# A change to a kernel

A Trainium2 kernel in Tile. Each change is traced through the code before it is run; then its result is given, and at the end why.

## The inputs

From the reference program:

~~~python
D_MODEL = 1024
BATCH = 1
SEQ = 256
DEPTH = 2
POOL_WINDOWS = (2, 4, 8, 16)
POOL_GROUPS = len(POOL_WINDOWS)
POOL_GROUP_DIM = D_MODEL // POOL_GROUPS
POOL_WIDTH = POOL_GROUPS * POOL_GROUP_DIM
ATTN_GROUPS = ((128, 1), (512, 4), (2048, 16))
HEADS_PER_GROUP = 4
N_HEADS = HEADS_PER_GROUP * len(ATTN_GROUPS)
HEAD_DIM = D_MODEL // 8
ATTN_WIDTH = N_HEADS * HEAD_DIM
ATTN_OUT = HEADS_PER_GROUP * HEAD_DIM
Q_BLOCK = 64
NEG_INF = -1e30
N_BUCKETS = 32
MAX_DISTANCE = 1024
D_FF = ((8 * D_MODEL // 3 + 255) // 256) * 256
CONV_WIDTH = 3
EPS = 1e-6
SPLITS = [int(s) for s in np.cumsum([POOL_WIDTH, ATTN_WIDTH, ATTN_WIDTH, ATTN_WIDTH, D_MODEL])]
IN_WIDTH = POOL_WIDTH + 3 * ATTN_WIDTH + 2 * D_MODEL
kernel_name = "hybrid_pool_dilated_attn_convffn_encoder"
_drawn_inputs = setup_inputs
def setup_inputs(seed: int = 0) -> dict:
    key = jax.random.key(seed)
    ks = jax.random.split(key, 16)
    f32 = jnp.float32
    def nrm(k, shape, scale):
        return jax.random.normal(k, shape, f32) * scale
    return {
        "x": nrm(ks[0], (BATCH, SEQ, D_MODEL), 1.0),
        "w_in": nrm(ks[1], (DEPTH, D_MODEL, IN_WIDTH), D_MODEL ** -0.5),
        "w_pool": nrm(ks[2], (DEPTH, POOL_GROUPS, POOL_GROUP_DIM, POOL_GROUP_DIM), POOL_GROUP_DIM ** -0.5),
        "pool_scale": 1.0 + nrm(ks[3], (DEPTH, POOL_WIDTH), 0.02),
        "w_a": nrm(ks[4], (DEPTH, POOL_WIDTH, D_MODEL), POOL_WIDTH ** -0.5),
        "w_b": nrm(ks[5], (DEPTH, ATTN_OUT, D_MODEL), ATTN_OUT ** -0.5),
        "w_o": nrm(ks[6], (DEPTH, D_MODEL, D_MODEL), D_MODEL ** -0.5),
        "norm1": 1.0 + nrm(ks[7], (DEPTH, D_MODEL), 0.02),
        "norm2": 1.0 + nrm(ks[8], (DEPTH, D_MODEL), 0.02),
        "w_up": nrm(ks[9], (DEPTH, D_MODEL, 2 * D_FF), D_MODEL ** -0.5),
        "conv_w": nrm(ks[10], (DEPTH, CONV_WIDTH, D_FF), CONV_WIDTH ** -0.5),
        "conv_b": nrm(ks[11], (DEPTH, D_FF), 0.01),
        "w_down": nrm(ks[12], (DEPTH, D_FF, D_MODEL), D_FF ** -0.5),
        "rel_bias": nrm(ks[13], (N_BUCKETS, N_HEADS), 0.2),
        "norm_f": 1.0 + nrm(ks[14], (D_MODEL,), 0.02),
    }
def setup_inputs(seed=0):
    import zlib
    import numpy as np
    out = dict(_drawn_inputs(seed))
    spreads = {}
    factors = {'pool_scale': 4.464,
     'norm1': 3.899,
     'norm2': 2.82,
     'conv_b': 8.0,
     'rel_bias': 3.55,
     'norm_f': 2.887}
    for name, (base, spread) in spreads.items():
        noise = np.random.default_rng([zlib.crc32(name.encode()), seed]).standard_normal(out[name].shape)
        drawn = base * np.exp(spread * noise) if base else spread * noise
        out[name] = __import__('jax').numpy.asarray(drawn.astype(out[name].dtype))
    for name, factor in factors.items():
        out[name] = (out[name] * factor).astype(out[name].dtype)
    return out
~~~

## The kernel

This version passes the check below. Parts that the changes do not touch are left out, as marked.

~~~python
from contextlib import ExitStack
import numpy as np
import concourse.bass as bass
import concourse.tile as tile
from concourse import mybir
from concourse._compat import with_exitstack
from concourse.masks import make_identity
F32 = mybir.dt.float32
F32R = mybir.dt.float32r
AF = mybir.ActivationFunctionType
ALU = mybir.AluOpType
AX = mybir.AxisListType
P = 128
D = 1024
S = 256
DEPTH = 2
KD = D // P
HD = 128
HPG = 4
NG = 3
NH = HPG * NG
AW = NH * HD
DFF = 2816
NF = DFF // P
EPS = 1e-6
NEG = -(2.0**100)
WINDOWS = (2, 4, 8, 16)
PAD = 8
C_Q, C_K, C_V, C_GP, C_GA = 1024, 1024 + AW, 1024 + 2 * AW, 1024 + 3 * AW, 2048 + 3 * AW
NT = 5
WARM = (5, 1, 2, 1)
PAIRS = (0, 1)
POOLED = {11: 0, 13: 1, 16: 2, 19: 3}
ORDER = "a0 g0 v0 a1 g1 a2 g2 a3 g3 a4 g4 r5 d0 d1 d2 d3 d4"
RING = 16
TWOS = (16, 20, 24, 28, 32, 36, 39, 43, 47, 51, 55)
VISITS = {
    "score": ((0, 1), (2, 3), (7, 8), (9, 10)), "expo": (2, 4, 9, 11), "norm": (3, 5, 10, 12),
    "turn": (4, 6, 11, 13), "parts": (12, 13, 19, 20), "weigh": (13, 14, 20, 21),
}
HALVES = (slice(0, 512), slice(512, D))
SEGMENTS = (HALVES, (slice(0, 512), slice(512, 768), slice(768, D)))
def _buckets(rel):
    n = -rel
    ret = (n < 0).astype(np.int32) * 16
    n = np.abs(n)
    large = 8 + (np.log(np.maximum(n, 1) / 8) / np.log(1024 / 8) * 8).astype(np.int32)
    large = np.minimum(large, 15)
    return (ret + np.where(n < 8, n, large)).astype(np.int32)
def _bias_table():
    t = np.zeros((33, NT, 256), np.float32)
    delta = np.arange(255) - 127
    for n, (e, dil) in enumerate(
        ((2 * delta, 1), (2 * delta + 1, 1), (2 * delta - 1, 1), (2 * delta, 4), (2 * delta, 16))
    ):
        valid = (e % dil == 0) & (np.abs(e) <= 64 * dil)
        b = _buckets(e)
        j = np.nonzero(valid)[0]
        t[b[j], n, j] = 1.0
        t[32, n, np.nonzero(~valid)[0]] = NEG
        t[32, n, 255] = NEG
    return np.roll(t[:, :, ::-1], -1, axis=2).reshape(33, NT * 256)
def _edge_table():
    rows = []
    for w in WINDOWS:
        h = w // 2
        left = [w / (i + h) for i in range(h)]
        right = [w / (S - i + h) for i in range(S - h + 1, S)]
        rows.append(left + right + [1.0] * (16 - w + 1))
    return np.asarray(rows, np.float32).reshape(1, 64)
class Weights:
    RAW, BUFS, LOOK = 3, 5, 3
    def __init__(self, tc, pool, idle):
        self.tc, self.nc, self.pool, self.idle = tc, tc.nc, pool, idle
        self.loads, self.pieces = [], []
        self.n_loaded, self.n_split, self.n_got = 0, 0, 0
        self.raw, self.split = {}, {}
        self.live = set()
        self.behind, self.n_behind = (), 0
        self.n_scaled, self.gains = 0, None
        self.due = 0
    def add(self, src, shape, cuts, tag=None):
        n = len(self.loads)
        self.loads.append((src, shape, tag))
        return [(n, cut, c_shape) for cut, c_shape in cuts]
    def use(self, pieces, slots=()):
        slots = list(slots) + [None] * len(pieces)
        self.pieces += [p + (slot,) for p, slot in zip(pieces, slots)]
    def load(self, upto):
        while self.n_loaded < min(upto, len(self.loads)):
            src, shape, tag = self.loads[self.n_loaded]
            name = f"raw{self.n_loaded}"
            if tag is None:
                t = self.pool.tile([P, *shape], F32, tag="raw", bufs=self.RAW, name=name)
            else:
                t = self.idle.tile([P, *shape], F32, tag=tag, name=name)
            parts = [(t[:, :, j], one) for j, one in enumerate(src)] if type(src) is tuple else [(t, src)]
            for out, one in parts:
                self.nc.sync.dma_start(out=out, in_=one)
            self.raw[self.n_loaded] = t
            self.n_loaded += 1
    def load_by(self, n):
        src, shape, tag = self.loads[self.n_loaded]
        t = self.pool.tile([P, *shape], F32, tag="raw", bufs=self.RAW, name=f"raw{self.n_loaded}")
        self.raw[self.n_loaded] = t
        self.n_loaded += 1
        step = shape[0] // n
        for c in range(0, shape[0], step):
            self.nc.sync.dma_start(out=t[:, c : c + step], in_=src[:, c : c + step])
            yield
    def queue_behind(self, insts, n):
        self.behind, self.n_behind = insts, self.n_split + n
    def _split(self, upto):
        nc = self.nc
        self.load(self.due)
        first = self.n_split
        while self.n_split < len(self.pieces):
            i = self.n_split
            n, cut, shape, slot = self.pieces[i]
            if i >= upto and (slot is None or i >= max(upto, first + 2) or i >= upto + 4 or i < 4):
                break
            if slot is None and len(self.live) == self.BUFS:
                break
            self.load(n + 1)
            with ExitStack() as queued:
                if i < self.n_behind:
                    for inst in self.behind:
                        queued.enter_context(self.tc.issue_after(inst.ins))
                for part in self.open_next():
                    for make in part:
                        make()
            self.due = n + self.RAW
    def open_next(self):
        nc, i = self.nc, self.n_split
        n, cut, shape, slot = self.pieces[i]
        if slot is None:
            self.live.add(i)
            h, l = (
                self.pool.tile([P, *shape], F32R, tag=tag, bufs=self.BUFS, name=f"{tag}{i}")
                for tag in ("wh", "wl")
            )
        else:
            tag, part, of = (*slot, 0, 1)[:3]
            if part == 0:
                self.shared = self.idle.tile([P, of, 2, *shape], F32R, tag=tag, name=f"{tag}{i}")
            h, l = self.shared[:, part, 0], self.shared[:, part, 1]
        src = cut(self.raw[n])
        self.split[i] = (h, l)
        self.n_split += 1
        if i >= self.n_scaled:
            return [(
                lambda: nc.scalar.copy(out=h, in_=src),
                lambda: nc.vector.tensor_sub(out=l, in0=src, in1=h.bitcast(F32)),
            )]
        def scaled(j):
            k = (i * shape[0] + j) % KD
            g = self.gains[:, k : k + 1]
            return (
                lambda: nc.scalar.activation(h[:, j], src[:, j], AF.Copy, scale=g),
                lambda: nc.vector.scalar_tensor_tensor(
                    out=l[:, j], in0=src[:, j], scalar=g, in1=h[:, j].bitcast(F32),
                    op0=ALU.mult, op1=ALU.subtract,
                ),
            )
        return [scaled(j) for j in range(shape[0])]
    def get(self, look=LOOK):
        i = self.n_got
        self.n_got += 1
        self._split(i + 1 + look)
        return i, self.split[i]
    def ahead(self, n):
        self._split(self.n_got + n)
    def free(self, i):
        self.live.discard(i)
@with_exitstack
def encoder(ctx, tc, x, w_in, w_pool, pool_scale, w_a, w_b, w_o, norm1, norm2, w_up, conv_w,
            conv_b, w_down, rel_bias, norm_f, onehot, edges, out):
    nc = tc.nc
    const = ctx.enter_context(tc.tile_pool(name="const", bufs=1))
    wpool = ctx.enter_context(tc.tile_pool(name="weights", bufs=1))
    big = ctx.enter_context(tc.tile_pool(name="big", bufs=1))
    sm = ctx.enter_context(tc.tile_pool(name="small", bufs=2))
    acc = ctx.enter_context(tc.tile_pool(name="acc", bufs=4, space=bass.MemoryType.PSUM))
    mmp = ctx.enter_context(tc.tile_pool(name="mmp", bufs=4, space=bass.MemoryType.PSUM))
    dram = ctx.enter_context(tc.tile_pool(name="dram", bufs=1, space=bass.MemoryType.DRAM))
    W = Weights(tc, wpool, big)
    def cols(w, c0):
        src = w[:, c0 : c0 + 256].rearrange("(k p) c -> p k c", p=P)
        return W.add(
            src, (8, 256), [((lambda t, j=j: t[:, :, j * P : (j + 1) * P]), (8, P)) for j in (0, 1)]
        )
    def rows(w, r0, n=2, c0=0, width=1024, tag=None, pieces=2):
        src = w[r0 : r0 + n * P, c0 : c0 + width].rearrange("(k p) c -> p k c", p=P)
        h = n // pieces
        return W.add(
            src, (n, width), [((lambda t, j=j: t[:, j * h : (j + 1) * h, :]), (h, width)) for j in range(pieces)],
            tag,
        )
    for l in range(DEPTH):
        for g in range(2):
            c0 = C_V + g * 512
            slots = (("m2", 0, 2), ("m2", 1, 2), ("ybig",), ("at2",)) if g == 0 else ()
            for j in range(l > 0 and g == 0, 2):
                tag = "k1" if l == 0 and g == 1 and j == 0 else None
                W.use(rows(w_in[l], j * 512, 4, c0, 512, tag), slots[2 * j : 2 * j + 2])
        if l == 0:
            W.n_scaled = len(W.pieces)
        def half_of(w, c0, half, n):
            for j in range(n):
                W.use(rows(w, j * 512, 4, c0 + half.start, 512))
# ... lines 211 to 234 left out
        slots = (("v1",), ("ybig",), ("at2",))
# ... lines 236 to 260 left out
    h = const.tile([P, 2, D], F32, name="h")
    xv = x[0].rearrange("(m t) d -> m t d", t=2)
    def gain(src):
        g = sm.tile([P, 2 * D], F32, tag="gain", bufs=1, name="gain")[:, 0:D]
        nc.sync.dma_start(out=g, in_=src.partition_broadcast(P))
        return g
    ident = const.tile([P, P], F32, name="ident")
    mhalf = const.tile([P, 1], F32, name="mhalf")
    gcol = const.tile([P, KD], F32, name="gcol")
    def begin():
        rows8 = sm.tile([KD, P], F32, tag="gain", bufs=1, name="grows")
        nc.scalar.dma_start(out=rows8, in_=norm1[0].rearrange("(k p) -> k p", p=P))
        first, second = W.load_by(4), W.load_by(2)
        def part_of_x(t, n):
            nc.sync.dma_start(out=h[:, t, HALVES[n]], in_=xv[:, t, HALVES[n]])
        part_of_x(0, 0)
        next(first)
# ... lines 278 to 285 left out
        ones = sm.tile([P, P], F32, tag="s", name="ones")
# ... lines 287 to 289 left out
        ps = mmp.tile([P, P], F32, tag="mm", name="gain_ps")
# ... lines 291 to 293 left out
        ps = mmp.tile([P, P], F32, tag="mm", name="warm_ps")
        warm(ps, ones, WARM[1])
        return lambda n: warm(ps, ones, n)
    def warm(ps, a, n):
        for _ in range(n):
            nc.tensor.matmul(ps, a, a, start=True, stop=True)
    prm = const.tile([P, DEPTH, 96], F32, name="prm")
    hps = const.tile([P, DEPTH, 8], F32, name="hps")
    edge = const.tile([P, 4, 16], F32, name="edge")
    def load_params():
        nc.sync.dma_start(out=edge.rearrange("p a b -> p (a b)"), in_=edges[0].partition_broadcast(P))
        for l in range(DEPTH):
            rowst = sm.tile([96, P], F32, tag="s", name="prow")
            nc.sync.dma_start(out=rowst[0:66, :], in_=conv_w[l].rearrange("w (f p) -> (w f) p", p=P))
            nc.sync.dma_start(out=rowst[66:88, :], in_=conv_b[l].rearrange("(f p) -> f p", p=P))
            nc.sync.dma_start(out=rowst[88:96, :], in_=pool_scale[l].rearrange("(f p) -> f p", p=P))
            pt = mmp.tile([P, 512], F32, tag="mm", name="prm_ps")
            nc.tensor.transpose(pt[:, :96], rowst, ident[:96, :96])
            nc.vector.tensor_copy(prm[:, l, :], pt[:, :96])
            nc.vector.tensor_scalar_mul(hps[:, l, :], prm[:, l, 88:96], 0.5)
    bt = const.tile([P, HPG, NT * P], F32, name="bt")
    def load_bias():
        oh = big.tile([P, NT * 256], F32, tag="ybig", name="onehot_sb")
        nc.gpsimd.memset(oh, 0.0)
        rb = sm.tile([P, P], F32, tag="s", name="rb")
        nc.gpsimd.memset(rb, 0.0)
        for r in (0, 64):
            nc.sync.dma_start(out=oh[r : r + 33, :], in_=onehot)
            for g in range(NG):
                cc = slice(32 * g, 32 * g + HPG)
                nc.sync.dma_start(out=rb[r : r + 32, cc], in_=rel_bias[:, g * HPG : (g + 1) * HPG])
        for g in range(NG):
            nc.gpsimd.memset(rb[32:33, 32 * g : 32 * g + HPG], 1.0)
        rr = big.tile([P, P], F32R, tag="xn", name="rr")
# ... lines 328 to 331 left out
        ohr = big.tile([P, NT * 256], F32R, tag="m2", name="onehot_r")
        nc.scalar.copy(out=ohr, in_=oh)
        return rr, ohr
    def build_bias(rr, ohr):
        fsb = big.tile([96, NT * 256], F32, tag="q1", name="fsb")
        for c0, groups in ((0, (0, 0)), (512, (0, 1)), (1024, (2,))):
            width = 256 * len(groups)
            ps = acc.tile([P, 512], F32, tag="acc", name="f_ps")
# ... lines 340 to 345 left out
        fd = dram.tile([1, HPG * NT * 256], F32, name="fd")
# ... lines 347 to 353 left out
    def bias_of(t, hh):
        b = bt[:, hh, P - 1 :] if t else bt[:, hh, 2 * P - 1 :]
        (pstep, pn), _ = b.ap
        return bass.AP(b.tensor, b.offset, [[pstep, pn], [(2, 3)[t] * P, 2], [P, 2], [-1, P]])
    class Norm:
        def __init__(self, fin, ahead=None):
            self.fin, self.ahead = fin, ahead
            self.xn = big.tile([P, 2, D], F32, tag="xn", name="xn")
            self.ss = [sm.tile([P, 4], F32, tag="ss", name="ss") for _ in range(2)]
        def add(self, t, n, cc, ps=None):
            ss = self.ss[t]
            if ps is not None:
                nc.vector.tensor_add(out=h[:, t, cc], in0=ps, in1=h[:, t, cc])
            junk = sm.tile([P, 512], F32, tag="s", name="junk")
            nc.scalar.activation(
                junk[:, 0 : cc.stop - cc.start], h[:, t, cc], AF.Square, scale=D**-0.5,
                accum_out=ss[:, n : n + 1],
            )
            if self.ahead is not None:
                nc.vector.tensor_mul(out=self.xn[:, t, cc], in0=h[:, t, cc], in1=self.ahead[:, cc])
            if n == 0:
                nc.gpsimd.tensor_scalar_add(ss[:, 3:4], ss[:, 0:1], EPS)
            else:
                nc.gpsimd.tensor_add(out=ss[:, 3:4], in0=ss[:, 3:4], in1=ss[:, n : n + 1])
            if cc.stop == D:
                r = sm.tile([P, 1], F32, tag="rstd", name="rstd")
                nc.gpsimd.tensor_tensor(out=r, in0=ss[:, 3:4], in1=mhalf, op=ALU.pow)
                return lambda: self.fin(t, r, self.xn[:, t, :])
            return None
    def to_channels(x2, psum, g):
        tag = "acc" if psum is acc else "mm"
        def fin(t, r, xn):
# ... lines 386 to 391 left out
            for n in range(2):
                pt = psum.tile([P, 4, P], F32, tag=tag, name="xt_ps")
# ... lines 394 to 407 left out
    def store(t, r, xn):
        ov = out[0].rearrange("(m t) d -> m t d", t=2)
        nc.vector.tensor_scalar_mul(xn[:, 0:512], xn[:, 0:512], r[:, 0:1])
        nc.sync.dma_start(out=ov[:, t, 0:512], in_=xn[:, 0:512])
        nc.scalar.mul(out=xn[:, 512:], in_=xn[:, 512:], mul=r[:, 0:1])
        nc.sync.dma_start(out=ov[:, t, 512:], in_=xn[:, 512:])
        yield
    def chunk_mm(ps, wh, wl, xh, xl, nk):
        for k in range(nk):
            nc.tensor.matmul(ps, wh(k), xh[:, k], start=(k == 0), stop=False)
            nc.tensor.matmul(ps, wh(k), xl[:, k], start=False, stop=False)
            nc.tensor.matmul(ps, wl(k), xh[:, k], start=False, stop=(k == nk - 1))
    def two_sums(ps, wh, wl, x2, nk):
        for k in range(nk):
            nc.tensor.matmul(ps, wh(k), x2[:, k], start=(k == 0), stop=False)
        for k in range(nk):
            nc.tensor.matmul(ps[:, 1], wl(k), x2[:, k, 0], start=False, stop=(k == nk - 1))
    def proj(x2):
        i, (wh, wl) = W.get()
        ps = mmp.tile([P, 2, S], F32, tag="mm", name="proj_ps")
        two_sums(ps, lambda k: wh[:, k, :], lambda k: wl[:, k, :], x2, KD)
        W.free(i)
        return ps[:, 0], ps[:, 1]
    def halves(a):
        return a.rearrange("p (t m) -> p t m", t=2)
    def in_order(a):
        return a.rearrange("p (m t) -> p t m", t=2)
    def add_up(out, sums):
        nc.scalar.copy(out=out, in_=sums[1])
        nc.vector.tensor_add(out=out, in0=sums[0], in1=out)
    def row_mm(ps, ah, al, wh, wl, first, last):
        nc.tensor.matmul(ps, ah, wh, start=first, stop=False)
        nc.tensor.matmul(ps, ah, wl, start=False, stop=False)
        nc.tensor.matmul(ps, al, wh, start=False, stop=last)
    def residual_mm(parts, n, done, hold=4, fill=None, ahead=0):
        ps = [[acc.tile([P, 512], F32, tag="acc", name="res_ps") for _ in range(2)] for _ in range(2)]
        def one(part, ps_, t, cc, start, stop):
            ah, al, wh, wl = part
            row_mm(ps_, ah[:, t], al[:, t], wh[:, 0, cc], wl[:, 0, cc], start, stop)
        held = []
        for k in range(n):
            ah, al = parts(k)
            i, (wh, wl) = W.get(W.LOOK + ahead * (k >= n - hold - 2))
            part = (ah, al, wh, wl)
            if k < n - hold:
                for t in range(2):
                    for c in range(2):
                        one(part, ps[t][c], t, slice(c * 512, c * 512 + 512), k == 0, False)
                W.free(i)
            else:
                held.append((i, part))
            yield
        then, half = None, None
        for t in range(2):
            for m, cc in enumerate(SEGMENTS[t]):
                c, c0 = divmod(cc.start, 512)
                res = ps[t][c][:, c0 : c0 + cc.stop - cc.start]
                if c0:
                    nc.vector.tensor_add(out=h[:, t, cc], in0=res, in1=h[:, t, cc])
                    res = mmp.tile([P, cc.stop - cc.start], F32, tag="mm", name="res2_ps")
                for j, (i, part) in enumerate(held):
                    one(part, res, t, cc, c0 != 0 and j == 0, j == hold - 1)
                if half:
                    run(half)
                    half = None
                if then and m:
                    half = then()
                    next(half)
                    then = None
                then = done(t, m, cc, res) or then
        if half:
            run(half)
        rest = fill() if fill else None
        half = then()
        next(half)
        if rest:
            rest()
        run(half)
        for i, _ in held:
            W.free(i)
    def run(gen):
        for _ in gen:
            pass
    def keep_order(engines=("PE", "Activation", "DVE")):
        traced = nc.cur_bb.bb.instructions
        first = traced[-1]
        yield
        start = next(k for k in reversed(range(len(traced))) if traced[k] is first) + 1
        before = {}
        for i in traced[start:]:
            e = i.engine.name
            if e in engines:
                if e in before:
                    info = mybir.DependencyInfo(mybir.DependencyClass.NoSync, mybir.DependencyReason.DATA)
                    tc.add_manual_dep(i, before[e].name, info, reason="source order")
                before[e] = i
    def v_tile():
        return acc.tile([P, 512], F32, tag="acc", name="v_ps")
    def v_sum(ps, x2, t, n, piece, of=4):
        _, (wh, wl) = piece
        passes = [(0, wh, 0), (0, wl, 0), (1, wh, 0), (0, wh, 1), (0, wl, 1), (1, wh, 1)]
        for m, (part, w, j) in enumerate(passes):
            nc.tensor.matmul(
                ps, x2[:, 2 * n + j, part, t, :], w[:, j, :], start=(n + m == 0),
                stop=(n == of - 1 and m == 5),
            )
    def by_rows(x2, of, visit=None, look=W.LOOK):
        ps = [mmp.tile([P, 512], F32, tag="mm", name="rows_ps") for _ in range(2)]
        for n in range(of):
            piece = W.get(look)
            for t in range(2):
                v_sum(ps[t], x2, t, n, piece, of)
            W.free(piece[0])
            if visit:
                visit()
        return ps
    def cross(out, in_, after=0):
        for _ in range(after):
            yield
        for i in range(4):
            for j in range(4):
                a, b = slice(32 * i, 32 * i + 32), slice(32 * j, 32 * j + 32)
                nc.sync.dma_start(out=out[b, i], in_=in_[a, j])
            yield
    def blocks_in_order(a):
        return a.rearrange("p (i r t) -> p t i r", i=4, t=2)
    def turn_rows(out, ps):
        for t in range(2):
            nc.vector.transpose(
                out=out[:, :, t].rearrange("p j c r -> p c j r"),
                in_=ps[t].rearrange("p (c j r) -> p c j r", c=4, j=4),
            )
    def blocks(out, in_):
        for i in range(4):
            for j in range(4):
                a, b = slice(32 * i, 32 * i + 32), slice(32 * j, 32 * j + 32)
                nc.vector.transpose(out=out[b, :, :, a], in_=in_[a, :, :, b])
                yield
    def two_parts(tag, name):
        return big.tile([P, KD, 2, 2, P], F32R, tag=tag, name=name)
    def begin_values_of_x():
        more = begin()
        W.gains = gcol
        raw_x = [
            big.tile([P, KD, 2, P], F32R, tag=tag, name=name) for tag, name in (("xn", "xuh"), ("q1", "xul"))
        ]
        xuh, xul = raw_x
        ss = [sm.tile([P, 4], F32, tag="ss", name="ss") for _ in range(2)]
        rs = [sm.tile([P, 1], F32, tag="rstd", name="rstd") for _ in range(2)]
        def turn_x(t, c0, n=4):
            ks = slice(c0, c0 + n)
            pt = mmp.tile([P, n, P], F32, tag="mm", name="xt_ps")
            for k in range(n):
                nc.tensor.transpose(pt[:, k, :], h[:, t, (c0 + k) * P : (c0 + k + 1) * P], ident)
            def keep():
                nc.scalar.copy(out=xuh[:, ks, t, :], in_=pt)
                nc.vector.tensor_sub(out=xul[:, ks, t, :], in0=pt, in1=xuh[:, ks, t, :].bitcast(F32))
            return keep
        def square(t, n):
            cc = HALVES[n]
            junk = sm.tile([P, 512], F32, tag="s", name="junk")
            if n == 0:
                nc.scalar.activation(
                    junk, h[:, t, cc], AF.Square, scale=D**-0.5, accum_out=ss[t][:, n : n + 1]
                )
            else:
                nc.vector.scalar_tensor_tensor(
# ... lines 575 to 582 left out
        def whole(n, tag):
            ks = slice(4 * n, 4 * n + 4)
            f = big.tile([P, 4, 2, P], F32, tag=tag, name="xu")
            nc.vector.tensor_add(out=f, in0=xuh[:, ks].bitcast(F32), in1=xul[:, ks].bitcast(F32))
            return f
        ps = [v_tile() for _ in range(2)]
        chunks, pieces = {}, []
        def split(k):
            if k % 2 == 0:
                pieces.append(W.n_split)
                chunks[k], chunks[k + 1] = W.open_next()
            return chunks[k]
        def product(t, k, kind):
            wh, wl = W.split[pieces[k // 2]]
            a, w = {"hh": (xuh, wh), "lh": (xul, wh), "hl": (xuh, wl)}[kind]
            first = k == 0 and kind == "hh"
            last = k == KD - 1 and kind == ("lh" if t else "hl")
            return nc.tensor.matmul(ps[t], a[:, k, t, :], w[:, k % 2, :], start=first, stop=last)
        def both(k):
            hi, lo = split(k)
            hi()
            return lo()
        def products(*steps):
            for t, k, kinds in steps:
                for kind in kinds:
                    last = product(t, k, kind)
            return last
# ... lines 610 to 645 left out
        W.n_got = W.n_split
# ... lines 647 to 651 left out
    def first_values(rs, raw_x, fs, done, pe, keep_values):
        xuh, xul = raw_x
        x2 = two_parts("x", "x2")
        rows = mmp.tile([P, 2, P], F32, tag="mm", name="r_ps")
# ... lines 656 to 669 left out
        for g in range(2):
# ... lines 671 to 674 left out
            for t in range(2):
                for n, (_, (wh, wl)) in enumerate(held):
                    for j in range(2):
                        k = 2 * n + j
                        for m, (a, w) in enumerate(((xuh, wh), (xuh, wl), (xul, wh))):
                            nc.tensor.matmul(
                                ps[t], a[:, k, t, :], w[:, j, :], start=(k + m == 0),
                                stop=(k == KD - 1 and m == 2),
                            )
            for i, _ in held:
                W.free(i)
        return x2
    for l in range(DEPTH):
        vh = big.tile([P, 2, 512], F32R, tag="v0", name="vh")
        vl = big.tile([P, 2, 512], F32R, tag="gates", name="vl")
        v = big.tile([P, 2, 2 * 512], F32, tag="v1", name="v")
# ... lines 691 to 716 left out
                            v_sum(ps, x2, t, n, held[n])
                    keep_values(t, g, ps)
                for i, _ in held:
                    W.free(i)
        if l == 0:
            load_params()
            with tc.issue_after(W.behind[1].ins):
                bias = build_bias(*load_bias())
        plh = big.tile([P, KD, 2, P], F32R, tag="ybig", name="plh")
        pll = big.tile([P, KD, 2, P], F32R, tag="at2", name="pll")
        pooled = {}
        def pool(gi):
            w = WINDOWS[gi]
            n, c = divmod(2 * gi, 4)
            u = sm.tile([P, 2, S + 2 * PAD], F32, tag="u", name="u")
            nc.vector.memset(u[:, :, 0:PAD], 0.0)
            nc.vector.memset(u[:, :, PAD + S :], 0.0)
            for j in range(2):
                nc.scalar.copy(out=blocks_in_order(u[:, j, PAD : PAD + S]), in_=u2[:, n, c + j])
            yield
            cur, n = u, S + 2 * PAD
            sh = 1
            while sh < w:
                nxt = sm.tile([P, 2, S + 2 * PAD], F32, tag="us", name="us")
                n -= sh
                nc.vector.tensor_add(
                    out=nxt[:, :, 0:n], in0=cur[:, :, 0:n], in1=cur[:, :, sh : sh + n]
                )
                cur = nxt
                sh *= 2
            yield
            hw = w // 2
            o = PAD - hw
            e = edge[:, gi, 0:hw].unsqueeze(1).to_broadcast([P, 2, hw])
            nc.vector.tensor_mul(out=cur[:, :, o : o + hw], in0=cur[:, :, o : o + hw], in1=e)
            if hw > 1:
                e = edge[:, gi, hw : w - 1].unsqueeze(1).to_broadcast([P, 2, hw - 1])
                r = slice(o + S - hw + 1, o + S)
                nc.vector.tensor_mul(out=cur[:, :, r], in0=cur[:, :, r], in1=e)
            pd = sm.tile([P, 2, S], F32, tag="us", name="pd")
            nc.vector.scalar_tensor_tensor(
                out=pd, in0=cur[:, :, o : o + S], scalar=1.0 / w, in1=u[:, :, PAD : PAD + S],
                op0=ALU.mult, op1=ALU.subtract,
            )
            ph, pl = plh[:, 2 * gi : 2 * gi + 2], pll[:, 2 * gi : 2 * gi + 2]
            yield
            pd = pd.rearrange("p k (m t) -> p k t m", t=2)
            nc.scalar.copy(out=ph, in_=pd)
            nc.vector.tensor_sub(out=pl, in0=pd, in1=ph.bitcast(F32))
            pooled[gi] = (ph, pl)
            yield
        def two_sets(rows, turned, visit, each=False):
            for n in range(2):
                ps = by_rows(x2, 4, visit)
                turn_rows(rows[:, :, n], ps)
                if each:
                    crossing.append(cross(turned[:, :, n], rows[:, :, n]))
            if not each:
                crossing.append(cross(turned, rows))
            return turned.rearrange("p i n t c r -> p n c t i r")
        def pair(tag, name, pool=big, **more):
            return pool.tile([P, 4, 2, 2, 4, 32], F32, tag=tag, name=name, **more)
        count, crossing, pooling = 0, [], []
        def early():
            nonlocal count
            count += 1
            if l == 0:
                next(bias, None)
            if crossing and next(crossing[0], "end") == "end":
                crossing.pop(0)
            if count in POOLED:
                pooling.append(pool(POOLED[count]))
            for one in pooling:
                next(one, None)
        ordered = keep_order()
        if l:
            next(ordered)
        both = big.tile([P, 2, 4, 2, 2, 4, 32], F32, tag="m2", name="u2")
        u2 = two_sets(both[:, 0], both[:, 1], early, True)
        if l == 0:
            next(ordered)
        qk1 = two_sets(pair("xn", "qk1_rows"), pair("q1", "qk1"), early)
        qk2 = two_sets(pair("gain", "qk2_rows", sm, bufs=1), pair("k1", "qk2"), early)
        def pool_out(po2):
            for j in range(2):
                i, (wh, wl) = W.get()
                for gg in range(2):
                    ph, pl = pooled[2 * j + gg]
                    for oc in range(2):
                        ps = mmp.tile([P, 2, P], F32, tag="mm", name="pool_ps")
                        cc = slice(oc * P, (oc + 1) * P)
                        chunk_mm(
                            ps, lambda k: wh[:, 2 * gg + k, cc], lambda k: wl[:, 2 * gg + k, cc], ph, pl, 2
                        )
                        c = 4 * j + 2 * gg + oc
                        sc = hps[:, l, c : c + 1]
                        nc.scalar.activation(po2[:, c, 0], ps, AF.Copy, scale=sc)
                        nc.vector.scalar_tensor_tensor(
                            out=po2[:, c, 1], in0=ps, scalar=sc, in1=po2[:, c, 0].bitcast(F32),
                            op0=ALU.mult, op1=ALU.subtract,
                        )
                    if gg:
                        W.free(i)
                    yield
        qh = big.tile([P, HPG, 2, P], F32R, tag="q0", name="qh")
        kh = big.tile([P, HPG, 2, P], F32R, tag="k0", name="kh")
        probs, sums, ptiles, split = {}, {}, {}, {}
        def score(hh, t):
            if t == 0:
                probs[hh] = sm.tile([P, 2, 512], F32, tag="s", name="probs")
                sums[hh] = [sm.tile([P, 2], F32, tag=tag, name=tag) for tag in ("nm", "z", "rz")]
            ps = acc.tile([P, 512], F32, tag="acc", name="s_ps")
            for m, (a, b) in enumerate(((qh, kh), (qh, kl), (ql, kh))):
                nc.tensor.matmul(
                    ps[:, 0:256], a[:, hh, t, :], b[:, hh].rearrange("p t m -> p (t m)"),
                    start=(m == 0), stop=(m == 2),
                )
            for g in (1, 2):
                nc.tensor.matmul(
                    ps[:, 128 + g * 128 : 256 + g * 128], *(a[:, hh, t] for a in keys[g - 1]),
                    start=True, stop=True,
                )
            s = probs[hh][:, t]
            nc.vector.tensor_add(
                out=s.rearrange("p (a b c) -> p a b c", a=2, b=2),
                in0=ps.rearrange("p (a b c) -> p a b c", a=2, b=2), in1=bias_of(t, hh),
            )
            nc.vector.tensor_reduce(
                out=sums[hh][0][:, t : t + 1], in_=s, axis=AX.X, op=ALU.max, negate=True
            )
        def expo(hh):
            nm, z, _ = sums[hh]
            for t in range(2):
                p, one = probs[hh][:, t], slice(t, t + 1)
                nc.scalar.activation(p, p, AF.Exp, bias=nm[:, one], accum_out=z[:, one])
        def norm(hh):
            _, z, rz = sums[hh]
            nc.vector.reciprocal(rz, z)
            for t in range(2):
                p = probs[hh][:, t]
                nc.vector.tensor_scalar(
                    out=p, in0=p, scalar1=rz[:, t : t + 1], scalar2=0.5, op0=ALU.mult, op1=ALU.mult
                )
        def turn(hh):
            pair, e = divmod(hh, 2)
            if e == 0:
                rows = sm.tile([P, 4, 2, 2, 4, 32], F32, tag="gain", bufs=1, name="rows")
                pt = big.tile([P, 4, 2, 2, 4, 32], F32, tag=("ybig", "xn")[pair], name="pt")
                ptiles[pair] = rows, pt
            rows, pt = ptiles[pair]
            nc.vector.transpose(
# ... lines 868 to 872 left out
        def parts(hh):
            pair, e = divmod(hh, 2)
            pt = ptiles[pair][1][:, :, e].rearrange("p i t c r -> p c t i r")
            pth = sm.tile([P, 2, 2, P], F32R, tag="us", name="pth")
            ptl = sm.tile([P, 2, 2, P], F32R, tag="us", name="ptl")
            for c in range(2):
                hi, lo = (a[:, c].rearrange("p t (i r) -> p t i r", i=4) for a in (pth, ptl))
                nc.scalar.copy(out=hi, in_=pt[:, c])
                nc.vector.tensor_sub(out=lo, in0=pt[:, c], in1=hi.bitcast(F32))
            split[hh] = pth, ptl, pt[:, 2:4]
        def weigh(hh):
            pth, ptl, pt = split.pop(hh)
            ps = acc.tile([P, 2, P], F32, tag="acc", name="o_ps")
# ... lines 886 to 889 left out
            for g in (1, 2):
                hd = (g - 1) * HPG + hh
                for t in range(2):
                    nc.tensor.matmul(
                        ps[:, t, :], v[:, t, hd * P : (hd + 1) * P], pt[:, g - 1, t, :],
                        start=False, stop=(g == 2 and t == 1),
                    )
            if not at2:
                at2.append(big.tile([P, HPG, 2, 2, P], F32R, tag="at2", name="at2"))
# ... lines 899 to 905 left out
        for hh, at in enumerate(VISITS["score"]):
# ... lines 907 to 909 left out
        def scaled_queries():
            q = big.tile([P, HPG, 2, P], F32, tag="at2", name="q")
            free = qk1.rearrange("p n c t i r -> p i n t c r")[:, :, 0].rearrange("p h t c r -> p h t (c r)")
            for qk, a in ((qk1, q), (qk2, free)):
                for hh in range(HPG):
                    o = a[:, hh].rearrange("p t (i r) -> p t i r", i=4)
                    nc.scalar.mul(out=o, in_=qk[:, 0, hh], mul=HD**-0.5)
                    yield
                keys.append((a, qk[:, 1]))
        at2 = []
        def step():
            if crossing and next(crossing[0], "end") == "end":
                crossing.pop(0)
            for f, *at in visits.pop(0):
                f(*at)
        qkl = big.tile([P, 2, HPG, 2, P], F32R, tag="xn", name="qkl")
        ql, kl = qkl[:, 0], qkl[:, 1]
        po2 = two_parts("m2", "po2")
        pool_parts = pool_out(po2)
        scaling = scaled_queries()
        for c in PAIRS:
            for n in range(4):
                src, rest = (halves(a) for a in proj(x2))
                if c == 0:
                    next(pool_parts)
                hd = 2 * c + n % 2
                scale = HD**-0.5 if n < 2 else 1.0
                hi, lo = ((qh, ql) if n < 2 else (kh, kl))
                nc.scalar.mul(out=hi[:, hd], in_=src, mul=scale)
                nc.vector.scalar_tensor_tensor(
                    out=lo[:, hd], in0=src, scalar=scale, in1=hi[:, hd].bitcast(F32),
                    op0=ALU.mult, op1=ALU.subtract,
                )
                nc.vector.scalar_tensor_tensor(
                    out=lo[:, hd], in0=rest, scalar=scale, in1=lo[:, hd].bitcast(F32),
                    op0=ALU.mult, op1=ALU.add,
                )
                if 4 * c + n < 6:
                    early()
                if c:
                    for _ in range(4):
                        next(scaling, None)
                if 4 * c + n >= 6:
                    step()
        run(scaling)
        ps = by_rows(x2, 4, step)
        for t in range(2):
            keep_values(t, 2, ps[t])
        for n, cc in enumerate(HALVES):
            ps = by_rows(x2, 4, step)
            if n == 0:
                pa = big.tile([P, 2, D], F32, tag="q1", name="pa")
            for t in range(2):
                nc.scalar.activation(pa[:, t, cc], ps[t], AF.Tanh, scale=0.5)
        way = big.tile([P, 2, 4, 2, 4, 32], F32, tag="k1", name="way")
        def merged(n, cc, visit):
            ps = by_rows(po2, 4, visit)
            for t in range(2):
                p = pa[:, t, cc]
                nc.vector.scalar_tensor_tensor(
                    out=p, in0=p, scalar=1.0, in1=ps[t], op0=ALU.add, op1=ALU.mult
                )
            if n:
                two = big.tile([P, 2, KD, 2, P], F32R, tag="m2", name="m2")
                m2.extend((two[:, 0], two[:, 1]))
            ps = by_rows(x2, 4, visit)
            th = big.tile([P, 2, 512], F32, tag=("q0", "k0")[n], name="th")
            for t in range(2):
                nc.scalar.activation(th[:, t], ps[t], AF.Tanh, scale=0.5)
            ps = by_rows(at2[0], 2, n and visit)
            for t in range(2):
                p = th[:, t]
                nc.vector.scalar_tensor_tensor(
                    out=p, in0=p, scalar=1.0, in1=ps[t], op0=ALU.add, op1=ALU.mult
                )
                nc.vector.tensor_add(out=p, in0=p, in1=pa[:, t, cc])
            return th
        def keep_merged(c0, t, m):
            hi, lo = (a[:, c0 : c0 + 4, t] for a in m2)
            if len(m.ap) == 4:
                hi, lo = (a.rearrange("p c (i r) -> p c i r", i=4) for a in (hi, lo))
            nc.scalar.copy(out=hi, in_=m)
            nc.vector.tensor_sub(out=lo, in0=m, in1=hi.bitcast(F32))
        m2 = []
        th = merged(0, HALVES[0], step)
        assert not any(visits) and not crossing
        next(ordered, None)
        g2 = gain(norm2[l])
        nc.vector.transpose(
            out=way[:, 0].rearrange("p j t c r -> p (t c) j r"),
            in_=th.rearrange("p t (c j r) -> p (t c) j r", c=4, j=4),
        )
        def first_half():
            yield from cross(way[:, 1], way[:, 0])
            for _ in range(2):
                yield
            for t in range(2):
                yield
                keep_merged(0, t, way[:, 1, :, t].rearrange("p i c r -> p c i r"))
        first = first_half()
        th = merged(1, HALVES[1], lambda: next(first, None))
        x2 = two_parts("x", "x2")
        norm = Norm(to_channels(x2, acc, g2))
        entry = []
        def begin_mlp():
            ps, held = v_tile(), [W.get() for _ in range(4)]
            for n in range(3):
                v_sum(ps, x2, 0, n, held[n])
            entry.extend((held, ps))
            return lambda: v_sum(ps, x2, 0, 3, held[3])
        out_mm = residual_mm(lambda k: (m2[0][:, k], m2[1][:, k]), KD, norm.add, fill=begin_mlp)
        for t in range(2):
            next(out_mm)
            pt = mmp.tile([P, 4, P], F32, tag="mm", name="mt_ps")
            for k in range(4):
                nc.tensor.transpose(pt[:, k, :], th[:, t, k * P : (k + 1) * P], ident)
            keep_merged(4, t, pt)
        run(out_mm)
        g1 = gain(norm1[l + 1] if l + 1 < DEPTH else norm_f)
        acth, actl = (
            [
                big.tile([P, n, 2, P], F32R, tag=tag, name=f"act{tag}")
                for tag, n in zip(tags, (HPG, NH - HPG, HPG))
            ]
            for tags in (("q0", "q1", "v0"), ("k0", "k1", "gates"))
        )
        acts = {}
        turned, pair, crossing = {}, [], []
        def turn_up(kind, n, ps):
            if kind != "g":
                pair[:] = (
                    big.tile([P, 4, 2, 2, 4, 32], F32, tag=tags[n % 2], name=name)
                    for tags, name in ((("at2", "ybig"), "up_rows"), (("xn", "v1"), "up_turned"))
                )
            rows, out = (a[:, :, int(kind == "g")] for a in pair)
            turn_rows(rows, ps)
            turned[kind, n] = out.rearrange("p i t c r -> p c t i r")
            if kind == "g":
                crossing.append(cross(pair[1], pair[0]))
            if kind == "r":
                crossing.append(cross(out, rows, 1))
        def rows_of(f):
            n, c = divmod(f, 4)
            return (turned["r", n][:, j + c] if n == 5 else turned[k, n][:, c] for k, j in (("a", 0), ("g", 2)))
        def two_up(f):
            a = sm.tile([P, 2, S], F32, tag="u", name="a")
            yg = sm.tile([P, 4, S], F32, tag="s", name="yg")
            for j in range(2):
                w0, w1, w2, b = (prm[:, l, i * NF + f + j : i * NF + f + j + 1] for i in range(4))
                av, _ = rows_of(f + j)
                aj, y = a[:, j], yg[:, j]
                nc.scalar.copy(out=blocks_in_order(aj), in_=av)
                nc.scalar.activation(y, aj, AF.Identity, bias=b, scale=w1)
                nc.vector.scalar_tensor_tensor(
                    out=y[:, 1:], in0=aj[:, : S - 1], scalar=w0, in1=y[:, 1:], op0=ALU.mult, op1=ALU.add
                )
                nc.vector.scalar_tensor_tensor(
                    out=y[:, : S - 1], in0=aj[:, 1:], scalar=w2, in1=y[:, : S - 1],
                    op0=ALU.mult, op1=ALU.add,
                )
            yield
            c = float(np.sqrt(2.0 / np.pi))
            y, g = yg[:, 0:2], yg[:, 2:4]
            y2 = sm.tile([P, 2, S], F32, tag="us", name="y2")
# ... lines 1074 to 1101 left out
        def begin_values():
            ps, held = v_tile(), late["pieces"] + [W.get() for _ in range(2)]
            for n in range(3):
                v_sum(ps, x2, 0, n, held[n])
            begun.extend((held, ps))
            return lambda: v_sum(ps, x2, 0, 3, held[3])
# ... lines 1108 to 1112 left out
        def unit():
            nonlocal count
            count += 1
            if crossing and next(crossing[0], "end") == "end":
                crossing.pop(0)
            if count in TWOS:
                open_two.append(two_up(2 * len(twos)))
                twos.append(count)
            for two in open_two:
                next(two, None)
# ... lines 1123 to 1147 left out
        next(ordered, None)
        assert 2 * len(twos) == NF and not crossing
        if l + 1 < DEPTH:
            x2 = two_parts("x", "x2")
# ... lines 1152 to 1155 left out
_INS = ['x', 'w_in', 'w_pool', 'pool_scale', 'w_a', 'w_b', 'w_o', 'norm1', 'norm2', 'w_up', 'conv_w',
        'conv_b', 'w_down', 'rel_bias', 'norm_f']
_OUTS = [((1, S, D), 'float32')]
def kernel(**inputs):
# ... lines 1160 to 1166 left out
    for name, a in given.items():
        arrays[f"in_{name}_dram"] = a
        args.append(
            nc.dram_tensor(f"in_{name}_dram", a.shape, mybir.dt.from_np(a.dtype), kind="ExternalInput").ap()
        )
    for i, (shape, dtype) in enumerate(_OUTS):
        dt = mybir.dt.from_np(np.dtype(dtype))
        args.append(nc.dram_tensor(f"out_{i}_dram", shape, dt, kind="ExternalOutput").ap())
# ... lines 1175 to 1180 left out
~~~

## The check

Each version is built for the chip and then run in the instruction-level simulator with its race detector on. The run must end, and the outputs must be finite and agree with the reference within bounds. A version can fail by a data race, a semaphore race, a deadlock, NaN or inf, wrong values, a read of memory that it has not written, or a refusal by the build. The simulator fills memory that was never written with NaN and refuses most reads of bytes that still belong to an earlier tile. Tile gives a tile its slot at its first write; tiles of one tag take their slots in the order in which the code first writes them, while other ready work may be reordered; a deadlock over slots is found when the kernel is built.

## Change 1, to the kernel above

~~~diff
--- before.py
+++ after.py
@@ -78,7 +78,7 @@
         self.live = set()
         self.behind, self.n_behind = (), 0
         self.n_scaled, self.gains = 0, None
-        self.due = 0
+        self.due, self.queue = 0, tc.nc.sync
     def add(self, src, shape, cuts, tag=None):
         n = len(self.loads)
         self.loads.append((src, shape, tag))
@@ -96,7 +96,7 @@
                 t = self.idle.tile([P, *shape], F32, tag=tag, name=name)
             parts = [(t[:, :, j], one) for j, one in enumerate(src)] if type(src) is tuple else [(t, src)]
             for out, one in parts:
-                self.nc.sync.dma_start(out=out, in_=one)
+                self.queue.dma_start(out=out, in_=one)
             self.raw[self.n_loaded] = t
             self.n_loaded += 1
     def load_by(self, n):
@@ -789,6 +789,7 @@
             for one in pooling:
                 next(one, None)
         ordered = keep_order()
+        W.queue = nc.scalar
         if l:
             next(ordered)
         both = big.tile([P, 2, 4, 2, 2, 4, 32], F32, tag="m2", name="u2")
@@ -994,6 +995,7 @@
         th = merged(0, HALVES[0], step)
         assert not any(visits) and not crossing
         next(ordered, None)
+        W.queue = nc.sync
         g2 = gain(norm2[l])
         nc.vector.transpose(
             out=way[:, 0].rearrange("p j t c r -> p (t c) j r"),
~~~

### Trace

1. Hunks in order.
 - Hunk 1: `self.due, self.queue = 0, tc.nc.sync` adds a Python attribute; no buffer changes.
 - Hunk 2: `self.queue.dma_start(out=out, in_=one)` in `load`; it touches the "raw" tag (3 slots) and the tagged loads in `big`.
 - Hunk 3: `W.queue = nc.scalar` after `ordered = keep_order()`, in each of the two layers.
 - Hunk 4: `W.queue = nc.sync` after `next(ordered, None)`, following `th = merged(0, HALVES[0], step)`.

2. Names. `W = Weights(tc, wpool, big)` sets `self.nc = tc.nc`, and `encoder` has `nc = tc.nc`, so `nc.scalar` and `tc.nc.sync` are engines of one object. `load_by` keeps `self.nc.sync`. Every `load` call finds the attribute, since it is set in `__init__`.

3. Is a weight load legal on the Activation queue? Source and destination are both F32: `self.pool.tile([P, *shape], F32, tag="raw"...)` from F32 inputs, so there is no cast. There is no transpose and no accumulate. The Trainium skill's DMA page makes ACT a hardware descriptor issuer for plain copies, and `nc.scalar.dma_start(out=rows8, ...)` is one already. PSUM is not touched.

4. Descriptor count per engine: `cols` loads `(8, 256)` per partition, runs of 1 KiB, 8 per partition; 128 partitions over 16 engines gives 64 descriptors. `rows` gives 4 runs of 2 KiB per partition, or 32. A tuple source writes `t[:, :, j]`, whose shape is in left-out lines; its destination and source APs are the ones used before. All are far below 65,535.

5. Does `keep_order` now catch the DMAs? It filters `e = i.engine.name` with engines "PE", "Activation", "DVE". A DMA issued from `nc.sync` has the SP engine and is skipped; one issued from `nc.scalar` has Activation and enters the chain. So between `next(ordered)` and the closing `next`, each weight DMA is ordered after the preceding ACT instruction and before the following one, in source order. The edges are NoSync on one engine.

6. Can that chain close a cycle? A raw load n must wait until one of the three slots is freed, that of load n-3 if the loads are freed in order, and so for the splits that read that load. In `_split`, `self.load(self.due)` runs at entry, with `self.due = n + self.RAW` set after a piece of load n was split. So with n = 10, due = 13 and loads up to 12 are emitted on the next call. Load 12 reuses the slot of load 9. Load 13 would need load 10's slot, and is emitted only when due reaches 14, after a piece of load 11.

7. Load 12 needs all pieces of load 9 split, traced earlier. Pieces are consumed in order, `i = self.n_split`, so by the time a piece of load 10 is split, all of load 9's pieces are traced. Their readers, `nc.scalar.copy(out=h, in_=src)` and `nc.vector.tensor_sub(...)`, are therefore earlier in source order.

8. Those readers write "wh"/"wl" slots, 5 each, whose earlier pieces must be released by matmuls. `if slot is None and len(self.live) == self.BUFS: break` makes a sixth piece wait until `W.free(i)` is called in the code, after the matmuls are traced. Every wait of an ACT DMA thus points at instructions earlier in source order, and an order following the source satisfies all edges.

9. What about `self.load(n + 1)`? It loads at most the raw of the piece about to be split, whose slot holder n-3 is already fully split. The same backward direction holds.

10. Tagged loads: `rows(..., tag)` uses "k1" only for l == 0, g == 1, at the start; other tags may lie in left-out lines 211 to 260. A tagged load issued on ACT inside the window would wait for earlier holders of that tag. Before, an SP load sat outside the chain and could drift later; now it is pinned. Its tile is first written in source order after earlier tiles of the tag, whose readers the code places earlier; a reader traced after the load would deadlock already on same-tag order only if something blocks it. The tags of those loads are not printed.

11. Layer 0 begins its window at `next(ordered)` only after `u2 = two_sets(...)`, while the queue switches earlier. `first = traced[-1]` anchors at the last traced instruction; a DMA there does no harm. Loads in that gap are on ACT without chain edges, scheduled freely.

12. `issue_after` with `self.behind` in `_split`: `self.load(n + 1)` runs outside the `ExitStack`, so loads get no edges there. `with tc.issue_after(W.behind[1].ins)` closes before the switch.

13. Races: raw tile readers wait on the DMA through tracked dependencies, and Tile derives the semaphores for either queue. The skill notes completion is not FIFO per issuing engine; nothing here leans on queue order. Neither queue carries a DMA transpose.

14. Values: same bytes, same destinations; arithmetic is untouched. The SBUF total is unchanged.

15. Forecast: the version should pass. The riskiest new access is the ACT-issued raw load pinned into the source-order chain; `self.due = n + self.RAW`, with in-order splits, closes it, leaving a residue of doubt for tagged loads in unprinted lines.

Verdict before the run: it passes the check (chance of passing: 84 in 100).

### Result

The version deadlocked.

~~~text
DeadlockException: Deadlock detected!
Tile raw19_961 (needed by I-962, InstDMACopy from kernel.py::99) is waiting for a slot of tag 'raw' of pool 'weights' (bufs=3); all of that tag's slots are held by raw16_842, raw17_903, raw18_943.
Tile pool_ps_1021 (needed by I-1022, InstMatmult from kernel.py::417) is waiting for a slot of tag 'mm' of pool 'mmp' (bufs=4); all of that tag's slots are held by pool_ps_1012, proj_ps_991, rows_ps_901, rows_ps_902.
If the tiles on a line above must be live at the same time, raise bufs= for their tag or give some of them another tag.
  line 1177, in kernel: with tile.TileContext(nc) as tc:
~~~

## Trying a fix

`raw19_961` waits for a "raw" slot while `raw16_842`, `raw17_903` and `raw18_943` hold all three. Layer 0 reads loads 0 to 15 two pieces each, so load 16 begins at piece 32. `proj` and `pool_out` then both take pieces, so their loads likely interleave: 16, 17, 16, 18, 17, 18. Splitting piece 33 sets `self.due = n + self.RAW` to 20, and the next `_split` emits load 19 before load 16's second piece is split. `W.queue = nc.scalar` puts that DMA into the Activation chain, ahead of the copy that would free its slot. The blocked chain likely leaves `pool_ps_1021` without an "mm" slot. A repair can bound early loads by the oldest load with an unsplit piece; doing so at `self.due` also covers load 20 after load 18's first piece.

~~~diff
--- before.py
+++ after.py
@@ -130,5 +130,5 @@
                     for make in part:
                         make()
-            self.due = n + self.RAW
+            self.due = min(p[0] for p in self.pieces[i:]) + self.RAW
     def open_next(self):
         nc, i = self.nc, self.n_split
~~~

The slice includes piece `i`, so `self.due` never exceeds its former value. Load 19 now follows the split of piece 35, after load 16's last readers; load 20 likewise waits for load 17. No slot or byte is added. Some loads are traced slightly later, and a tagged load in unprinted lines could still meet a holder whose reader comes later in the chain. That remains the main risk, and a smaller one than the fault closed. Chance of passing: 82 in 100.

The patched version passed the check.

The run confirms that the bound at `self.due` closes the deadlock; it was not run on a chip. It cures the fault, keeps both `W.queue` lines and gives up some look-ahead of loads. The order "16, 17, 16, 18, 17, 18" was a guess at unprinted `use` lines, and with it "to 20": the ids up to `proj_ps_991` leave room for two loads in that call, which fits 21.

## Why change 1 failed

The rule is in the code: within its window `keep_order` chains every traced Activation instruction in source order, and with `W.queue = nc.scalar` that includes the weight DMAs. A DMA in the chain may therefore not wait for an Activation instruction traced after it, nor for an instruction that depends on one. The copy of a piece that is still unsplit is the first kind, and the `tensor_sub` that reads the copy's output is the second. The passing kernel was protected by the SP queue: `engines` does not name it, so a DMA traced early could still be ordered after the last read of its slot.

On a chip. The build stops while the instructions are being ordered, so no program exists and nothing reaches a chip.

The trace in hindsight. Step 7 went wrong: "Pieces are consumed in order, `i = self.n_split`, so by the time a piece of load 10 is split, all of load 9's pieces are traced." Piece index order was taken for load order, without checking that the piece tuples' `n` never falls back. The printed `if c == 0: next(pool_parts)` was the place to look, since it takes a piece between two heads, and `cols` cuts two pieces from one load. The `use` lines for these pieces are left out, so the exact order is inferred. The patch lowers `self.due` only where a piece not yet split has a smaller load number, so its pass shows that the numbers do fall back.

Step 8's "Every wait of an ACT DMA thus points at instructions earlier in source order" falls with it, as does the closure in step 15. Step 9's "already fully split" loses its ground, though the message does not show it false. Step 5 had correctly found the chain. The patched version supplies what step 7 assumed for the early loads: its bound looks at every piece not yet split.

To carry over. When DMAs move onto an engine whose instructions are chained in source order, check for each load that no reader of the slot it reuses is a later instruction of that chain or depends on one. It is enough that every such reader is traced before the load and waits for no slot that an instruction traced later frees. List the `get` order against the load numbers rather than assuming they rise together.
